# A change to a kernel

A Trainium2 kernel in Tile. Each change is traced through the code before it is run; then its result is given, and at the end why.

## The inputs

From the reference program:

~~~python
D_MODEL = 1024
BATCH = 1
SEQ = 256
DEPTH = 1
CHUNK = 64
Q_BLOCK = 128
ROPE_THETA = 500000.0
EPS = 1e-6
NEG = -1e30
MLA_HEADS = 8
MLA_Q_LORA = 384
MLA_KV_LORA = 256
MLA_NOPE = 64
MLA_ROPE = 32
MLA_V = 64
DSA_HEADS = 8
DSA_HEAD_DIM = 64
DSA_ROT = DSA_HEAD_DIM // 4
IDX_HEADS = 8
IDX_DIM = 64
IDX_ROT = IDX_DIM // 4
DSA_TOPK_MAX = 256
N_GROUPS = 8
EXPERTS_PER_GROUP = 4
N_EXPERTS = N_GROUPS * EXPERTS_PER_GROUP
EXPERT_FF = 256
TOPK_IN_GROUP = 2
IN_SIZES = (
    MLA_Q_LORA,
    MLA_KV_LORA,
    MLA_ROPE,
    DSA_HEADS * DSA_HEAD_DIM,
    DSA_HEADS * DSA_HEAD_DIM,
    DSA_HEADS * DSA_HEAD_DIM,
    IDX_HEADS * IDX_DIM,
    IDX_DIM,
    IDX_HEADS,
    D_MODEL,
    D_MODEL,
)
IN_WIDTH = sum(IN_SIZES)
kernel_name = 'hybrid_mla_dsa_hier_moe_block'
_drawn_inputs = setup_inputs
def setup_inputs(seed: int = 0) -> dict:
    key = jax.random.key(seed)
    ks = jax.random.split(key, 20)
    f32 = jnp.float32
    L = DEPTH
    def dense(k, shape, fan_in):
        return jax.random.normal(k, shape, f32) * (fan_in ** -0.5)
    def gain(k, shape):
        return 1.0 + 0.05 * jax.random.normal(k, shape, f32)
    return {
        'x': jax.random.normal(ks[0], (BATCH, SEQ, D_MODEL), f32),
        'norm_mix_g': gain(ks[1], (L, D_MODEL)),
        'w_in': dense(ks[2], (L, D_MODEL, IN_WIDTH), D_MODEL),
        'mla_q_norm_g': gain(ks[3], (L, MLA_Q_LORA)),
        'w_uq': dense(ks[4], (L, MLA_Q_LORA, MLA_HEADS * (MLA_NOPE + MLA_ROPE)), MLA_Q_LORA),
        'mla_kv_norm_g': gain(ks[5], (L, MLA_KV_LORA)),
        'w_uk': dense(ks[6], (L, MLA_KV_LORA, MLA_HEADS * MLA_NOPE), MLA_KV_LORA),
        'w_uv': dense(ks[7], (L, MLA_KV_LORA, MLA_HEADS * MLA_V), MLA_KV_LORA),
        'w_o_a': dense(ks[8], (L, MLA_HEADS * MLA_V, D_MODEL), MLA_HEADS * MLA_V),
        'w_o_b': dense(ks[9], (L, DSA_HEADS * DSA_HEAD_DIM, D_MODEL), DSA_HEADS * DSA_HEAD_DIM),
        'w_out': dense(ks[10], (L, D_MODEL, D_MODEL), D_MODEL),
        'norm_ffn_g': gain(ks[11], (L, D_MODEL)),
        'w_router_group': dense(ks[12], (L, D_MODEL, N_GROUPS), D_MODEL),
        'b_router_group': 0.01 * jax.random.normal(ks[13], (L, N_GROUPS), f32),
        'w_router_expert': dense(ks[14], (L, D_MODEL, N_EXPERTS), D_MODEL),
        'b_router_expert': 0.01 * jax.random.normal(ks[15], (L, N_EXPERTS), f32),
        'w_gate': dense(ks[16], (L, N_EXPERTS, D_MODEL, EXPERT_FF), D_MODEL),
        'w_up': dense(ks[17], (L, N_EXPERTS, D_MODEL, EXPERT_FF), D_MODEL),
        'w_down': dense(ks[18], (L, N_EXPERTS, EXPERT_FF, D_MODEL), EXPERT_FF),
        'final_norm_g': gain(ks[19], (D_MODEL,)),
    }
def setup_inputs(seed=0):
    import zlib
    import numpy as np
    out = dict(_drawn_inputs(seed))
    spreads = {}
    factors = {'mla_q_norm_g': 5.627,
     'mla_kv_norm_g': 3.59,
     'b_router_group': 18.985,
     'b_router_expert': 59.188,
     'norm_ffn_g': 2.952}
    for name, (base, spread) in spreads.items():
        noise = np.random.default_rng([zlib.crc32(name.encode()), seed]).standard_normal(out[name].shape)
        drawn = base * np.exp(spread * noise) if base else spread * noise
        out[name] = __import__('jax').numpy.asarray(drawn.astype(out[name].dtype))
    for name, factor in factors.items():
        out[name] = (out[name] * factor).astype(out[name].dtype)
    return out
~~~

## The kernel

This version passes the check below. Parts that the changes do not touch are left out, as marked.

~~~python
import math
from contextlib import ExitStack
import numpy as np
import concourse.bass as bass
import concourse.tile as tile
from concourse import mybir
from concourse._compat import with_exitstack
F32 = mybir.dt.float32
F32R = mybir.dt.float32r
I32 = mybir.dt.int32
AF = mybir.ActivationFunctionType
ALU = mybir.AluOpType
AX = mybir.AxisListType
PSUM = bass.MemoryType.PSUM
S, D = 256, 1024
KT = D // 128
EPS = 1e-6
NEG = -1e30
TAKEN = -3e38
NG, EPG, NE = 8, 4, 32
HEAT = 4
CAP = 32
GRP = EPG * CAP
TOPK = 64
PER_GROUP = 3 * EPG
RING = 4
COLS = {"mla": (0, 744), "idx": (744, 512), "qb": (1256, 512), "kb": (1768, 512), "vb": (2280, 512),
        "ga": (2792, 1024), "gb": (3816, 1024)}
GIVEN = ((0, 672), (2720, 2792), (2208, 2720), (672, 1184), (1184, 1696), (1696, 2208), (2792, 4840))
def slab_plan():
    plan, off = {}, 0
    def add(name, kind, arg, n):
        nonlocal off
        plan.setdefault(name, []).append((off, n, kind, arg))
        off += 128 * n
    def proj(name, c0, w, nks):
        k = 0
        for nk in nks:
            add(name, "w_in", (k, nk, c0, w), nk * w)
            k += nk
    proj("mla", *COLS["mla"], (1, 1, 2, 2, 2))
    proj("idx", *COLS["idx"], (4, 4))
# ... lines 43 to 60 left out
def block_kernel(ctx: ExitStack, tc: tile.TileContext, a, out, cap=CAP):
    nc = tc.nc
    plan, _ = slab_plan()
    cp = ctx.enter_context(tc.tile_pool(name="cp", bufs=1))
    rp = ctx.enter_context(tc.tile_pool(name="rp", bufs=1))
    wk = ctx.enter_context(tc.tile_pool(name="wk", bufs=2))
    psA = ctx.enter_context(tc.tile_pool(name="psA", bufs=4, space=PSUM))
    psT = ctx.enter_context(tc.tile_pool(name="psT", bufs=1, space=PSUM))
    psS = ctx.enter_context(tc.tile_pool(name="psS", bufs=2, space=PSUM))
    def after(i, j):
        tc.add_manual_dep(i.ins, j.ins.name, nosync, reason="the latter goes first")
    nosync = mybir.DependencyInfo(mybir.DependencyClass.NoSync, mybir.DependencyReason.DATA)
    def shaped(v, shape):
        if len(shape) == 3:
            v = v.rearrange("p (a b) -> p a b", b=shape[2])
        elif len(shape) == 4:
            v = v.rearrange("p (a b c) -> p a b c", b=shape[2], c=shape[3])
        elif len(shape) == 5:
            v = v.rearrange("p (a b c d) -> p a b c d", b=shape[2], c=shape[3], d=shape[4])
        return v
    first = {}
    def at(place, shape, dt=F32R, name="r"):
        n = int(np.prod(shape[1:]))
        t = rp.tile([128, 2048], dt, tag=place,
                    name=name)
        return shaped(t[:, :n], shape)
    def pa(name="a"):
        return psA.tile([128, 512], F32, tag="a", name=name)
    t_turn = [0]
    def pt(name="t", which=None):
        if which is None:
            which = t_turn[0] = 1 - t_turn[0]
        return psT.tile([128, 512], F32, tag=f"t{which}", name=name)
    def pss(name="s"):
        return psS.tile([128, 512], F32, tag="s", name=name)
    def bc(ap, n, axis=1):
        p, m = ap.shape
        return ap[:, None, :].to_broadcast([p, n, m]) if axis == 1 else ap[:, :, None].to_broadcast([p, m, n])
    warm = cp.tile([128, 1], F32, name="warm")
    nc.gpsimd.memset(warm, 1.0)
    nc.scalar.activation(warm, warm, AF.Sqrt)
    zeros = wk.tile([128, 512], mybir.dt.bfloat16, tag="b2", name="zeros", bufs=3)
    nc.vector.memset(zeros, 0.0)
    warmth = p = pss()
    for _ in range(6):
        nc.tensor.matmul(p, zeros[:, :128], zeros, start=True, stop=True)
    ident = cp.tile([128, 128 + 21], F32, name="ident")
    nc.sync.dma_start(ident, a["idg"])
# ... lines 109 to 114 left out
    cst = cp.tile([128, a["cst"].shape[1] - 448], F32, name="cst")
    early = wk.tile([128, 768], F32, tag="early", name="early", bufs=1)
    def load_consts():
        nc.sync.dma_start(early[:, 0:448], a["cst"][:, 0:448])
        nc.sync.dma_start(cst, a["cst"][:, 448:])
# ... lines 120 to 125 left out
    slot = cst[:, 264:296]
# ... lines 127 to 129 left out
    ident_r = cp.tile([128, 128], F32R, name="ident_r")
    nc.gpsimd.tensor_copy(ident_r, ident)
    slabs = []
    order = [p for nm in ("mla", "idx", "vb", "uq", "ukv", "qb", "kb") for p in plan[nm]]
# ... lines 134 to 136 left out
    for off, n, _, _ in order + plan["w_out"][0::2] + plan["w_out"][1::2]:
        slabs.append((a["w_att"][off:off + 128 * n].rearrange("(p n) -> p n", n=n), n))
    n_att = len(slabs)
    for i in range(NG * PER_GROUP):
        off = i * 128 * 2048
        slabs.append((a["w_moe"][off:off + 128 * 2048].rearrange("(p n) -> p n", n=2048), 2048))
    ring = [f"G{i}" for i in range(RING)]
    ahead = ["C1", "B3"]
# ... lines 145 to 149 left out
    while len(where) < n_last:
        where.append(where[-n_ring])
    fin_at = where[-n_ring]
    where += where[1 - n_ring:5 - n_ring]
    ob_at, scr_at = where[5 - n_ring - 4:7 - n_ring - 4]
    before = [max((i for i in range(j) if where[i] == where[j]), default=-1) for j in range(len(slabs))]
    def may_issue(j, cur):
        if j < n_att:
            return j <= max(cur, len(ahead) - 1) + RING
        if before[j] < n_att:
            free = {"S0": 0, "S1": 0, "H0": -4}.get(where[j], -1 - RING)
            return before[j] < issued[0] and cur >= n_att + free
        return before[j] < cur
    issued, tiles, loads = [0, n_att], {}, {}
    def issue(j):
        ap, n = slabs[j]
        tiles[j] = at(where[j], [128, n], F32, f"w{j}")
        cuts = (0, 1024, n) if j >= len(slabs) - 3 else (0, n)
        for c0, c1 in zip(cuts, cuts[1:]):
            d = loads[j] = nc.sync.dma_start(tiles[j][:, c0:c1], ap[:, c0:c1])
        if where[j] in first:
            tc.add_manual_dep(d.ins, first[where[j]].name, nosync, reason="order of a place's holders")
        if n_att <= j < n_att + 2:
            after(d, loads[10])
        first[where[j]] = d.ins
    w_r = shaped(early[:, 448:], [128, KT, 40])
    b_r = cp.tile([128, 40], F32, name="b_r")
    def load_routing():
        nc.sync.dma_start(early[:, 448:], a["w_r"])
        nc.sync.dma_start(b_r, a["b_r"].to_broadcast([128, 40]))
        nc.gpsimd.tensor_mul(w_r, w_r, bc(g_ffn, 40, axis=2))
    nxt, g_fin = [0], []
    def take():
        j = nxt[0]
        nxt[0] += 1
        for i, end in enumerate((n_att, len(slabs))):
            while issued[i] < end and may_issue(issued[i], j):
                issue(issued[i])
                issued[i] += 1
                if issued[0] == 3 and i == 0:
                    load_consts()
                if issued[0] == n_att and i == 0:
                    load_routing()
                if i and issued[1] == len(slabs) - 4:
                    g_fin.append(at(fin_at, [128, D], F32, "g_fin"))
                    nc.sync.dma_start(g_fin[0], a["g_fin"].to_broadcast([128, D]))
        return j, tiles.pop(j)
    splits = []
    def split(src, gs=None, place=None):
        n = src.shape[-1]
        if place is None:
            place = f"S{len(splits) % 3}"
            splits.append(place)
        t = at(place, [128, 2, 1024])
        hi, lo = t[:, 0, :n], t[:, 1, :n]
        if gs is None:
            first[place] = nc.scalar.copy(hi, src).ins
            nc.vector.tensor_sub(lo, src, hi.bitcast(F32))
            return hi, lo
        w = n // gs.shape[1]
        for i in range(gs.shape[1]):
            cs = slice(i * w, (i + 1) * w)
            made = evac_g(hi[:, cs], lo[:, cs], src[:, cs], gs[:, i:i + 1])
            first[place] = made[0].ins
            if len(splits) == 1:
                after(made[0], his[0])
                after(made[1], scaled[0])
            if len(splits) == 3:
                his.append(made[0])
        return hi, lo
    def split_late(src, gs=None):
        if not halves:
            halves.extend(t[:, i] for t in [at(f"S{z}", [128, 2, 2, 512]) for z in range(2)] for i in range(2))
        hi, lo = (halves[0][:, z] for z in range(2))
        halves.append(halves.pop(0))
        if gs is None:
            nc.scalar.copy(hi, src)
            nc.vector.tensor_sub(lo, src, hi.bitcast(F32))
        else:
            evac_g(hi, lo, src, gs)
        return hi, lo
    halves = []
    def evac(hi, lo, ps, place=None):
        i = nc.scalar.copy(hi, ps)
        if place:
            first[place] = i.ins
        return i, nc.vector.tensor_sub(lo, ps, hi.bitcast(F32))
    def evac_g(hi, lo, ps, g):
        return nc.scalar.mul(hi, ps, g), nc.vector.scalar_tensor_tensor(lo, ps, g, hi.bitcast(F32), op0=ALU.mult,
                                                                        op1=ALU.subtract)
    def mm3(out_, lh, ll, rh, rl, start, stop):
        i = nc.tensor.matmul(out_, lh, rh, start=start, stop=False)
        nc.tensor.matmul(out_, lh, rl, start=False, stop=False)
        nc.tensor.matmul(out_, ll, rh, start=False, stop=stop)
        return i
    def heat(bank, n):
        m = ident_r.bitcast(mybir.dt.bfloat16)
        for _ in range(n):
            nc.tensor.matmul(bank[:, 256:], m[:, :128], m, start=True, stop=True)
    row_halves = slice(0, 64), slice(64, 128)
    def mm3_pair(both, start, stop):
        for l, r, s0, s1 in ((1, 3, start, False), (1, 4, False, False), (2, 3, False, stop)):
            for ops in both:
                nc.tensor.matmul(ops[0], ops[l], ops[r], start=s0, stop=s1)
    scr_turn = [0]
    def sumsq(src, n, dst, scr=None):
        if scr is None:
            scr_turn[0] = 1 - scr_turn[0]
            scr = wk.tile([128, 512], mybir.dt.bfloat16, tag=f"gt{scr_turn[0]}", name="scr", bufs=1)[:, :n]
        return nc.scalar.activation(scr, src, AF.Square, accum_out=dst)
    eps = cp.tile([128, 1], F32, name="eps")
    nc.gpsimd.memset(eps, EPS)
    def early_root(part, n, tag):
        v = wk.tile([128, 2], F32, tag=tag + "v", name=tag + "v")
        nc.vector.tensor_scalar(v[:, 0:1], part, 1.0 / n, EPS, op0=ALU.mult, op1=ALU.add)
        nc.vector.tensor_scalar(v[:, 1:2], v[:, 0:1], -0.5, None, op0=ALU.mult)
        return v[:, 0:1], v[:, 1:2]
    def inv_root(part, n, tag, early=None, r=None, steps_=False):
        v, half = early or (eps, -0.5 * EPS)
        t = wk.tile([128, 2], F32, tag=tag + "t", name=tag + "t")
        r = wk.tile([128, 1], F32, tag=tag + "r", name=tag + "r") if r is None else r
        nc.scalar.activation(t[:, 0:1], part, AF.Sqrt, bias=v, scale=1.0 / n)
        def rest():
            nc.vector.tensor_scalar(t[:, 1:2], part, -0.5 / n, half, op0=ALU.mult, op1=ALU.add)
            yield
            nc.vector.reciprocal(r, t[:, 0:1])
            yield
            nc.vector.scalar_tensor_tensor(t[:, 0:1], r, t[:, 1:2], r, op0=ALU.mult, op1=ALU.mult)
            yield
            nc.vector.scalar_tensor_tensor(r, t[:, 0:1], 1.5, r, op0=ALU.add, op1=ALU.mult)
            yield
        if steps_:
            return rest()
        for _ in rest():
            pass
        return r
    hT_h, hT_l = at("H0", [128, KT, S]), at("H1", [128, KT, S])
    scaled, his = [], []
    r1 = cp.tile([128, 2, 3], F32, name="r1")
    def x_turned(t):
        for q in range(2):
            p = pt()
            for k in range(4):
                c = (4 * q + k) * 128
                i = nc.tensor.transpose(p[:, k * 128:(k + 1) * 128], x[:, t, c:c + 128], ident)
            if t == 0:
                for _ in range((1, 5)[q]):
                    after(nc.tensor.matmul(warmth, zeros[:, :128], zeros, start=True, stop=True), i)
            sl = (slice(None), slice(4 * q, 4 * q + 4), slice(t * 128, (t + 1) * 128))
            i, j = evac(hT_h[sl], hT_l[sl], p.rearrange("p (k q) -> p k q", k=4))
            his.append(i)
            scaled.append(j)
    def normed(t):
        ss = wk.tile([128, 2], F32, tag="ss0", name="ss0")
        for h in range(2):
            after(sumsq(x[:, t, h * 512:(h + 1) * 512], 512, ss[:, h:h + 1]), his[-1])
        inv_root(ss[:, 1:2], D, "n0", early_root(ss[:, 0:1], D, "n0"), r1[:, t, 0:1])
        nc.vector.tensor_scalar(r1[:, t, 1:2], r1[:, t, 0:1], 0.125, None, op0=ALU.mult)
        nc.vector.tensor_scalar(r1[:, t, 2:3], r1[:, t, 0:1], 0.5, None, op0=ALU.mult)
    def project(nslabs, w, lhs, g=None):
# ... lines 310 to 315 left out
        for _ in range(nslabs):
            j, raw = take()
            nk = raw.shape[1] // w
            step = max(1, 1024 // w)
            for k0 in range(0, nk, step):
                m = min(step, nk - k0)
                hi, lo = split(raw[:, k0 * w:(k0 + m) * w], None if g is None else g[:, k:k + m])
                for t in range(2):
                    ts = slice(t * 128, (t + 1) * 128)
                    for kk in range(m):
                        for b in range(2 if w > 512 else 1):
                            cs = slice(kk * w + 512 * b, kk * w + (w if b else min(w, 512)))
                            first_ = k + kk == 0
                            i = mm3(out_[t][b], lh[:, k + kk, ts], ll[:, k + kk, ts], hi[:, cs], lo[:, cs],
                                    first_ and (b == 0 or t == 0), k + kk == total - 1 and (b == 0 or t == 1))
                            if b and first_:
                                if t:
                                    tc.add_manual_dep(i.ins, opened.ins.name, nosync, reason="a bank's first product")
# ... lines 334 to 336 left out
    def rope(v, cos, sin, nh, rot):
        hf = rot // 2
        m = wk.tile([128, 2, 256], F32, tag="b2", name="m", bufs=3)
        m1, m2 = (shaped(m[:, z, :nh * rot], [128, nh, rot]) for z in range(2))
        nc.vector.tensor_mul(m1, v, bc(cos, nh))
        nc.vector.tensor_mul(m2, v, bc(sin, nh))
        nc.vector.tensor_sub(v[:, :, :hf], m1[:, :, :hf], m2[:, :, hf:])
        nc.vector.tensor_add(v[:, :, hf:], m1[:, :, hf:], m2[:, :, :hf])
    H = (hT_h, hT_l)
    qiT = at("Q0", [128, 2, 4, S])
    kiT = at("T2", [128, 2, S])
    wi = cp.tile([128, 2, 8], F32, name="wi")
    bias = wk.tile([128, 2, 256], F32R, tag="b3", name="bias", bufs=1)
    e0 = at("E0", [128, 2048], F32)
    kpe = cp.tile([128, 2, 32], F32, name="kpe")
# ... lines 352 to 354 left out
    def staged():
        st_turn[0] = 1 - st_turn[0]
        return e0[:, 768 * st_turn[0]:768 * st_turn[0] + 768]
    def transposed4(st, t, tT, place=None):
        ts = slice(t * 128, (t + 1) * 128)
        p = pt()
        for c in range(4):
            nc.tensor.transpose(p[:, c * 128:(c + 1) * 128], st[:, c * 128:(c + 1) * 128], ident)
        evac(tT[:, 0, :, ts], tT[:, 1, :, ts], p.rearrange("p (c q) -> p c q", c=4), place)
    def indexer_heads(acc):
        for t in range(2):
            st = staged()
            nc.scalar.mul(st[:, 0:512], acc[t][0], r1[:, t, 0:1])
            rope(st[:, :512].rearrange("p (h d) -> p h d", d=64)[:, :, :16], cos_b[:, t], sin_b[:, t], 8, 16)
            transposed4(st, t, qiT)
    def indexer_key(st, t):
        nc.vector.tensor_scalar(wi[:, t], st[:, 736:744], float(np.float32(8 ** -0.5)), 0.125, op0=ALU.mult,
                                op1=ALU.mult)
        rope(st[:, 672:688].rearrange("p (h d) -> p h d", h=1), cos_b[:, t], sin_b[:, t], 1, 16)
        ts = slice(t * 128, (t + 1) * 128)
        k2 = shaped(e0[:, 1920:], [128, 2, 64])
        nc.vector.tensor_copy(k2, bc(st[:, 672:736], 2))
        p = pt()
        nc.tensor.transpose(p[:, :128], k2.rearrange("p a b -> p (a b)"), ident)
        evac(kiT[:, 0, ts], kiT[:, 1, ts], p[:, :128])
    def select(j):
        nk = 128 * (j + 1)
        per = 512 // nk
        qs = slice(j * 128, (j + 1) * 128)
        sc = e0[:, 1664:1920] if j else e0[:, 1536:1664]
        for h0 in range(0, 4, per):
            p = [pss() for _ in range(2)]
            for i in range(per):
                mm3_pair([(p[z][:, i * nk:(i + 1) * nk], qiT[ps_, 0, h0 + i, qs], qiT[ps_, 1, h0 + i, qs],
                           kiT[ps_, 0, :nk], kiT[ps_, 1, :nk]) for z, ps_ in enumerate(row_halves)], True, True)
            for z in range(2):
                rl = wk.tile([128, 512], F32, tag="b2", name="rl", bufs=3)
                nc.scalar.activation(rl, p[z], AF.Relu)
                for i in range(per):
                    h = 4 * z + h0 + i
                    nc.vector.scalar_tensor_tensor(sc, rl[:, i * nk:(i + 1) * nk], wi[:, j, h:h + 1],
                                                   adm[:, 256 - nk:] if h == 0 else sc, op0=ALU.mult, op1=ALU.add)
        for r in range(TOPK // 8):
            m8 = wk.tile([128, 8], F32, tag="m8", name="m8")
            nc.vector.max(out=m8, in_=sc)
            nc.vector.match_replace(out=sc, in_to_replace=m8, in_values=sc, imm_value=TAKEN)
        nc.vector.tensor_scalar(bias[:, j, :nk], sc, -2e38, NEG, op0=ALU.is_gt, op1=ALU.mult)
    def latents(acc):
        csb = []
        for t in range(2):
# ... lines 405 to 407 left out
            ss = wk.tile([128, 2], F32, tag="ckss", name="ckss")
            rs = []
            for c, n, z in ((0, 384, 0), (384, 256, 1)):
                sumsq(st[:, c:c + n], n, ss[:, z:z + 1])
                rs.append(inv_root(ss[:, z:z + 1], n, f"c{z}"))
            nc.vector.tensor_copy(kpe[:, t], st[:, 640:672])
            rope(kpe[:, t:t + 1], cos_a[:, t], sin_a[:, t], 1, 32)
            nc.vector.tensor_scalar(st[:, 0:384], st[:, 0:384], rs[0], None, op0=ALU.mult)
            nc.vector.tensor_scalar(st[:, 384:640], st[:, 384:640], rs[1], None, op0=ALU.mult)
            csb.append(st)
        for c0, n, dst in ((0, 2, cqT[:, :, 0:2]), (2, 1, cqT[:, :, 2:3]), (3, 2, ckT)):
            p = pt()
# ... lines 420 to 427 left out
    def quad_of(place, u):
        v = at(place, [128, 2, 4, S])
        i = nc.gpsimd.tensor_copy(v[96:98, 0], bc(arows[96:98, 256 * u:256 * u + 256], 4))
        nc.gpsimd.tensor_scalar(v[96:98, 1], bc(adm[96:98], 4), 0.0, None, op0=ALU.mult)
        first[place] = i.ins
        return v
    def heads96(stg, t, quads):
        ts = slice(t * 128, (t + 1) * 128)
        for q4, v in enumerate(quads):
            p = pt()
            for i in range(4):
                h = q4 * 4 + i
                nc.tensor.transpose(p[:96, i * 128:(i + 1) * 128], stg[:, h * 96:(h + 1) * 96], ident)
            evac(v[:96, 0, :, ts], v[:96, 1, :, ts], p[:96].rearrange("p (c q) -> p c q", c=4))
    vs = at("V0", [128, 2, 2, 512], F32)
    def values(acc, v, normal=False):
        for t in range(2):
            if normal:
                nc.scalar.mul(v[:, t], acc[t][0], r1[:, t, 0:1])
            else:
                nc.scalar.copy(v[:, t], acc[t][0])
        return v
    def dsa_heads(acc, tT, z, place):
        for t in range(2):
            st = staged()
            nc.scalar.mul(st[:, :512], acc[t][0], r1[:, t, z:z + 1])
            rope(st[:, :512].rearrange("p (h d) -> p h d", d=64)[:, :, :16], cos_b[:, t], sin_b[:, t], 8, 16)
            transposed4(st, t, tT, place)
    turn = [1]
    def attend(quad, scores, v, oT, op):
        turn[0] = 1 - turn[0]
        place = f"T{turn[0]}"
        PT = at(place, [128, 4, 3, 128], F32)
        for j, h0, n in ((0, 0, 4), (1, 0, 2), (1, 2, 2)):
            nk = 128 * (j + 1)
            p = pss()
            for i in range(n):
                scores(p[:, i * nk:(i + 1) * nk], 4 * quad + h0 + i, j, nk)
            nm = wk.tile([128, 4], F32, tag="nm", name="nm")[:, :n]
            nc.vector.tensor_reduce(nm, p.rearrange("p (h k) -> p h k", h=n), axis=AX.X, op=ALU.max, negate=True)
            P = wk.tile([128, 512], F32, tag="b2", name="P", bufs=3)
            sm = wk.tile([128, 4], F32, tag="sm", name="sm")[:, :n]
            for i in range(n):
                nc.scalar.activation(P[:, i * nk:(i + 1) * nk], p[:, i * nk:(i + 1) * nk], AF.Exp,
                                     bias=nm[:, i:i + 1], scale=1.0, accum_out=sm[:, i:i + 1])
            rs = wk.tile([128, 4], F32, tag="rs", name="rs")[:, :n]
            nc.vector.reciprocal(rs, sm)
            for i in range(n):
                nc.vector.tensor_scalar(P[:, i * nk:(i + 1) * nk], P[:, i * nk:(i + 1) * nk], rs[:, i:i + 1], None,
                                        op0=ALU.mult)
            tp = pt()
            for b in range(4):
                nc.tensor.transpose(tp[:, b * 128:(b + 1) * 128], P[:, b * 128:(b + 1) * 128], ident)
            if j == 0:
                first[place] = nc.scalar.copy(PT[:, :, 0], tp.rearrange("p (h q) -> p h q", h=4)).ins
            else:
                nc.scalar.copy(PT[:, h0:h0 + 2, 1:3], tp.rearrange("p (h b q) -> p h b q", h=2, b=2))
            yield
        o = pss("o")
        for c in range(2):
            for b in range(2):
                for i in range(2):
                    r = slice(64 * i, 64 * i + 64)
                    h = 2 * c + i
                    nc.tensor.matmul(o[r, c * 256 + 128 * b:(c + 1) * 256], v[:, b, 64 * (4 * quad + h):][:, :64],
                                     PT[:, h, 0:2] if b == 0 else PT[:, h, 2], start=b == 0, stop=b == 1)
        evac(oT[:, 0, 2 * quad:2 * quad + 2], oT[:, 1, 2 * quad:2 * quad + 2], o.rearrange("p (c q) -> p c q", c=2), op)
        yield
    def attend_pairs(quad, v, oT, op):
        turn[0] = 1 - turn[0]
        place = f"T{turn[0]}"
        PT = at(place, [128, 4, 3, 128], F32)
        for j in range(2):
            nk = 128 * (j + 1)
            qs = slice(j * 128, (j + 1) * 128)
            p = [pss()[:, :2 * nk] for _ in range(2)]
            for z in range(2):
                nc.tensor.matmul(p[z].rearrange("p (h k) -> p h k", h=2), ident_r, bc(bias[:, j, :nk], 2), start=True,
                                 stop=False)
            for i in range(2):
                h = 2 * quad + i
                mm3_pair([(p[z][:, i * nk:(i + 1) * nk], qbT[r, 0, h, qs], qbT[r, 1, h, qs], kbT[r, 0, h, :nk],
                           kbT[r, 1, h, :nk]) for z, r in enumerate(row_halves)], False, i == 1)
            for z in range(2):
                nm = wk.tile([128, 4], F32, tag="nm", name="nm")[:, :2]
                nc.vector.tensor_reduce(nm, p[z].rearrange("p (h k) -> p h k", h=2), axis=AX.X, op=ALU.max, negate=True)
                if j or not z:
                    P = wk.tile([128, 512], F32, tag="b2", name="P", bufs=3)
                Pz = P[:, 256 * z:256 * z + 256] if j == 0 else P
                sm = wk.tile([128, 4], F32, tag="sm", name="sm")[:, :2]
                for i in range(2):
                    nc.scalar.activation(Pz[:, i * nk:(i + 1) * nk], p[z][:, i * nk:(i + 1) * nk], AF.Exp,
                                         bias=nm[:, i:i + 1], scale=1.0, accum_out=sm[:, i:i + 1])
                rs = wk.tile([128, 4], F32, tag="rs", name="rs")[:, :2]
                nc.vector.reciprocal(rs, sm)
                for i in range(2):
                    nc.vector.tensor_scalar(Pz[:, i * nk:(i + 1) * nk], Pz[:, i * nk:(i + 1) * nk], rs[:, i:i + 1], None,
                                            op0=ALU.mult)
                if z == 0 or j:
                    tp = pt()
                for b in range(2 * (j + 1)):
                    c = 256 * z + 128 * b if j == 0 else 128 * b
                    nc.tensor.transpose(tp[:, c:c + 128], P[:, c:c + 128], ident)
                if j:
                    nc.scalar.copy(PT[:, 2 * z:2 * z + 2, 1:3], tp.rearrange("p (h b q) -> p h b q", h=2, b=2))
                elif z:
                    first[place] = nc.scalar.copy(PT[:, :, 0], tp.rearrange("p (h q) -> p h q", h=4)).ins
            yield
        o = pss("o")
        for c in range(2):
            for b in range(2):
                for i in range(2):
                    r = slice(64 * i, 64 * i + 64)
                    h = 2 * quad + 4 * c + i
                    nc.tensor.matmul(o[r, c * 256 + 128 * b:(c + 1) * 256], v[:, b, 64 * h:64 * h + 64],
                                     PT[:, 2 * c + i, 0:2] if b == 0 else PT[:, 2 * c + i, 2], start=b == 0, stop=b == 1)
        evac(oT[:, 0, quad::2], oT[:, 1, quad::2], o.rearrange("p (c q) -> p c q", c=2), op)
        yield
    def steps(g, n):
        with tc.high_priority(400):
            for _ in range(n):
                next(g, None)
    def scores_a(p, h, j, nk):
        qs = slice(j * 128, (j + 1) * 128)
        q, k = qa[h // 4], ka[h // 4]
        mm3(p, q[:98, 0, h % 4, qs], q[:98, 1, h % 4, qs], k[:98, 0, h % 4, :nk], k[:98, 1, h % 4, :nk], True, True)
    issue(0)
    issued[0] = 1
    nc.sync.dma_start(x[:, 1], xv[:, 1])
    with tc.high_priority():
        x_turned(0)
    x_turned(1)
    acc_m = project(5, 744, H, g_mix)
    for t in range(2):
        normed(t)
    nc.sync.dma_start(arows[96:98], a["arows"])
    latents(acc_m)
    acc = project(2, 512, H, g_mix)
    accv = project(2, 512, H, g_mix)
    indexer_heads(acc)
    vb = values(accv, vs[:, 1], True)
    qa = [quad_of("B0", 0), quad_of("B2", 0)]
    ka = [quad_of("B1", 1), quad_of("B3", 1)]
    accq = project(2, 768, (cqT[:, 0], cqT[:, 1]), g_q)
    for t in range(2):
        st = staged()
        nc.scalar.mul(st[:, :512], accq[t][0], float(np.float32(96 ** -0.5)))
        nc.scalar.mul(st[:, 512:], accq[t][1], float(np.float32(96 ** -0.5)))
        rope(st.rearrange("p (h d) -> p h d", d=96)[:, :, 64:96], cos_a[:, t], sin_a[:, t], 8, 32)
        heads96(st, t, qa)
    select(0)
    acck = project(1, 512, (ckT[:, 0], ckT[:, 1]), g_kv)
    for t in range(2):
        st = staged()
        sv = st.rearrange("p (h d) -> p h d", d=96)
        nc.scalar.copy(sv[:, :, :64], acck[t][0].rearrange("p (h d) -> p h d", d=64))
        nc.vector.tensor_copy(sv[:, :, 64:96], bc(kpe[:, t], 8))
        heads96(st, t, ka)
    select(1)
    acck = project(1, 512, (ckT[:, 0], ckT[:, 1]), g_kv)
    va = values(acck, vs[:, 0])
    oaT = at("Q0", [128, 2, 4, S])
    A = [attend(quad, scores_a, va, oaT, "Q0") for quad in range(2)]
    acc = project(2, 512, H, g_mix)
    steps(A[0], 3)
    qbT = at("C0", [128, 2, 4, S])
    dsa_heads(acc, qbT, 1, "C0")
    steps(A[1], 1)
    steps(A[0], 1)
    acc = project(2, 512, H, g_mix)
    steps(A[1], 2)
    kbT = at("C1", [128, 2, 4, S])
    dsa_heads(acc, kbT, 0, "C1")
    steps(A[1], 1)
    obT = at("C1", [128, 2, 4, S])
    B = [attend_pairs(quad, vb, obT, "C1") for quad in range(2)]
    steps(B[0], 2)
    steps(B[1], 1)
    steps(B[0], 1)
    steps(B[1], 2)
    def project_late(nslabs, lhs, banks, g=None):
        lh, ll = lhs
        total, k = 4 * nslabs, 0
        for _ in range(nslabs):
            j, raw = take()
            for kk in range(4):
                hi, lo = split_late(raw[:, kk * 512:(kk + 1) * 512], None if g is None else g[:, k:k + 1])
                for t in range(2):
                    ts = slice(t * 128, (t + 1) * 128)
                    mm3(banks[t], lh[:, k, ts], ll[:, k, ts], hi, lo, k == 0, k == total - 1)
                k += 1
        return banks
    y = at("B3", [128, 2, D], F32)
    yT = []
    def parted(h, t):
        p = pt()
        for f in range(4):
            c = (4 * h + f) * 128
            nc.tensor.transpose(p[:, f * 128:(f + 1) * 128], y[:, t, c:c + 128], ident)
        hi, lo = (yT[-1][:, z, :, t * 128:(t + 1) * 128] for z in range(2))
        v = p.rearrange("p (f q) -> p f q", f=4)
        nc.scalar.mul(hi, v, 0.5)
        nc.vector.scalar_tensor_tensor(lo, v, 0.5, hi.bitcast(F32), op0=ALU.mult, op1=ALU.subtract)
    acc = []
    def out_product(t, h, kk, k, hi, lo):
        ts = slice(t * 128, (t + 1) * 128)
        mm3(acc[2 * t + h], yT[kk][:, 0, k, ts], yT[kk][:, 1, k, ts], hi, lo, kk == 0 and k == 0, kk == 1 and k == 3)
    def out_half(h, kk):
        j, raw = take()
        for k in range(4):
            hi, lo = split_late(raw[:, k * 512:(k + 1) * 512])
            for t in range(2):
                out_product(t, h, kk, k, hi, lo)
    for oT in (oaT, obT):
        for h in range(2):
            banks = project_late(2, H, [pa() for _ in range(2)], g_mix)
            hs = slice(512 * h, 512 * h + 512)
            gt = []
            for t in range(2):
                gt.append(wk.tile([128, 512], F32, tag=f"gt{t}", name="gt", bufs=1))
                tanh = nc.scalar.activation(gt[t], banks[t], AF.Tanh, scale=r1[:, t, 2:3])
            banks = project_late(1, (oT[:, 0], oT[:, 1]), [pa() for _ in range(2)])
            if oT is obT:
                yT.append(at(("Q0", "H0")[h], [128, 2, 4, S]))
            for t in range(2):
                if oT is oaT:
                    nc.vector.scalar_tensor_tensor(y[:, t, hs], gt[t], 1.0, banks[t], op0=ALU.add, op1=ALU.mult)
                    continue
                nc.vector.scalar_tensor_tensor(gt[t], gt[t], 1.0, banks[t], op0=ALU.add, op1=ALU.mult)
                nc.vector.tensor_add(y[:, t, hs], gt[t], y[:, t, hs])
                parted(h, t)
    after(nc.scalar.activation(warm, ones[:, :1], AF.Sqrt), tanh)
    x2 = x
    ss2 = cp.tile([128, 2, 3], F32, name="ss2")
    x2T = {}
    lgp = []
    r2 = cp.tile([128, 2], F32, name="r2")
    def sm(shape, name):
        n = int(np.prod(shape[1:]))
        return shaped(cp.tile([128, n], F32, name=name), shape)
    def added(c0, n, t, ps):
        cs = slice(c0, c0 + n)
        nc.vector.tensor_add(x2[:, t, cs], ps, x[:, t, cs])
    def squared(c0, n, t, i):
        sumsq(x2[:, t, c0:c0 + n], n, ss2[:, t, i:i + 1])
    def turned(k0, n, t, m):
# ... lines 674 to 678 left out
        if k0 % 4 == 0:
            x2T[key] = (wk.tile([128, 4, 128], F32, tag="b3", name="x2T", bufs=1) if key == (0, 0) else
                        wk.tile([128, 4, 128], F32, tag="b2", name="x2T", bufs=3))
        pv, dst = p.rearrange("p (k q) -> p k q", k=4), x2T[key][:, k0 % 4:k0 % 4 + n]
        def kept():
            nc.scalar.copy(dst[:, :m], pv[:, :m])
            if m < n:
                nc.vector.tensor_copy(dst[:, m:], pv[:, m:n])
        return kept
    def logits(k0, n, t):
        if k0 == 0:
            lgp.append(pss())
        for k in range(k0, k0 + n):
            nc.tensor.matmul(lgp[t][:, :40], x2T[t, k // 4][:, k % 4], w_r[:, k], start=(k == 0), stop=(k == KT - 1))
    lg = cp.tile([128, 2, 40], F32, name="lg")
# ... lines 694 to 699 left out
    def chosen(t):
# ... lines 701 to 709 left out
        yield
        nc.vector.scalar_tensor_tensor(shaped(el[:, t], [128, NG, EPG]), bc(other[:, t], EPG, axis=2), NEG,
                                       shaped(lg[:, t, NG:], [128, NG, EPG]), op0=ALU.mult, op1=ALU.add)
        yield
# ... lines 714 to 721 left out
    P_and_hT = wk.tile([128, 768], F32, tag="early", name="P", bufs=1)
    P_ = shaped(P_and_hT[:, :4 * GRP], [128, 2, 2, GRP])
    hT_ = shaped(P_and_hT[:, 4 * GRP:], [128, EPG, 2, CAP])
    Pr = wk.tile([128, 2, GRP], F32, tag="P0", name="Pr", bufs=1)
    def place_of(t, cum):
        nc.vector.scalar_tensor_tensor(place[:, t], cum, 1.0, sel[:, t], op0=ALU.add, op1=ALU.mult)
    def slots(grp, t, eng):
        dst = P_[:, grp % 2, t].rearrange("p (e s) -> p e s", e=EPG)
        nc.vector.tensor_tensor(dst, bc(slot, EPG), bc(place[:, t, EPG * grp:EPG * grp + EPG], CAP, axis=2),
                                op=ALU.is_equal)
        yield
        eng.tensor_scalar(Pr[:, t], P_[:, grp % 2, t], r2[:, t:t + 1], None, op0=ALU.mult)
        yield
    def placed(t, cum):
        place_of(t, cum)
        yield
        yield from slots(0, t, nc.vector)
    tokens = [wk.tile([128, 4, GRP], F32, tag=f"gt{z}", name="tok", bufs=1) for z in range(2)]
    def gather(c, t, p):
        for k in range(4 * c, 4 * c + 4):
            kk = k - 4 * c
            nc.tensor.matmul(p[:, kk * GRP:(kk + 1) * GRP], x2[:, t, k * 128:(k + 1) * 128], Pr[:, t],
                             start=(t == 0 and kk == 0), stop=(t == 1 and kk == 3))
    def kept_tokens(c, p):
        nc.vector.tensor_mul(tokens[c], p.rearrange("p (k s) -> p k s", k=4), bc(g_ffn[:, 4 * c:4 * c + 4], GRP, axis=2))
    OA = [[None, None], [None, None]]
    def residual(i):
        t, h, c = i // 4, i // 2 % 2, i % 2
        if c == 0:
            OA[t][h] = pa("OA")
        c0 = 256 * c
        nc.tensor.matmul(OA[t][h][:, c0:c0 + 256], ident, x2[:, t, h * 512 + c0:h * 512 + c0 + 256], start=c == 0,
                         stop=False)
    acc += [pa() for _ in range(4)]
    acc = [acc[i] for i in (0, 2, 1, 3)]
# ... lines 757 to 765 left out
    def last_product(t, k):
        out_product(t, 1, 1, k, *last[k])
# ... lines 768 to 786 left out
    def in_turn(*chains):
        chains = list(chains)
        while chains:
            chains = [c for c in chains if next(c, chains) is not chains]
    in_turn(inv_root(ss2[:, 0, 1:2], D, "n20", early[0], r2[:, 0:1], True))
    squared(512, 512, 1, 1)
    kept = turned(4, 4, 1, 4)
    logits(4, 4, 0)
    kept()
    cums = [pt("cum") for _ in range(2)]
    in_turn(inv_root(ss2[:, 1, 1:2], D, "n21", early[1], r2[:, 1:2], True), chosen(0))
    logits(4, 4, 1)
    residual(0)
    residual(1)
    heat(lgp[0], 6)
    nc.tensor.matmul(cums[0][:, :NE], tri, sel[:, 0], start=True, stop=True)
    nc.tensor.matmul(cums[1][:, :NE], ones, sel[:, 0], start=True, stop=False)
    residual(2)
    residual(3)
# ... lines 806 to 808 left out
    gx = [pss("gx") for _ in range(2)]
    nc.tensor.matmul(cums[1][:, :NE], tri, sel[:, 1], start=False, stop=True)
    heat(lgp[0], 3)
    gather(0, 0, gx[0])
# ... lines 813 to 820 left out
    def weigh():
# ... lines 822 to 825 left out
        for t in range(2):
            nc.scalar.activation(ge[:, t], gl[:, t], AF.Exp, bias=neg[:, 0, t:t + 1], accum_out=wg[:, t:t + 1])
            nc.scalar.activation(wts[:, t], el[:, t], AF.Exp, bias=neg[:, 1, t:t + 1])
        for t in range(2):
            nc.vector.scalar_tensor_tensor(wts[:, t], wts[:, t], 1.0, sel[:, t], op0=ALU.mult, op1=ALU.mult,
# ... lines 831 to 835 left out
    plb = wk.tile([128, 2, 256], F32R, tag="b3", name="pl", bufs=1)
    flag = cp.tile([1, 1], I32, name="flag")
    def places(grp):
        p = pss("pl")
        for t in range(2):
            nc.tensor.matmul(p[:, t * 128:(t + 1) * 128], P_[:, grp % 2, t], ident, start=True, stop=True)
        for t in range(2):
            nc.tensor.matmul(p[:, 256:256 + EPG], P_[:, grp % 2, t], wts[:, t, EPG * grp:EPG * grp + EPG],
# ... lines 844 to 847 left out
        def kept():
            pl = plb[:, grp % 2]
            nc.scalar.copy(pl, p[:, :256])
            ws = wk.tile([128, 1], F32, tag="ws", name="ws")
            scr = wk.tile([128, EPG], F32, tag="wsx", name="wsx")
            nc.vector.scalar_tensor_tensor(scr, p[:, 256:256 + EPG], 1.0, own, op0=ALU.mult, op1=ALU.mult, accum_out=ws)
            pls[grp] = pl, ws
            if grp == 0:
                most = sm([128, 1], "most")[:1]
                nc.vector.tensor_reduce(most, p[:1, 272:272 + NE], axis=AX.X, op=ALU.max)
                nc.vector.tensor_scalar(flag, most, float(cap), None, op0=ALU.is_gt)
# ... lines 859 to 861 left out
    def gate_up(n, c, w):
# ... lines 863 to 865 left out
        G = Gss[n]
        for kk in range(0, 4, 2):
            for z in range(2):
                for o in range(2):
                    nc.tensor.matmul(G[quarters[2 * z + o], :256], tokens[c][:, kk + o, CAP * e:CAP * e + CAP],
                                     w[:, (kk + o) * 512 + z * 256:(kk + o) * 512 + (z + 1) * 256],
                                     start=(c == 0 and kk == 0), stop=(c == 1 and kk == 2))
        def kept():
            Gs = wk.tile([128, 256], F32, tag="b2", name="Gs", bufs=3)
            nc.scalar.copy(Gs, G[:, :256])
            Gss[n] = G, Gs
        return kept
    def hidden(n):
        grp, e = divmod(n, EPG)
        G, Gs = Gss.pop(n)
        HT = G[:, 256:384]
        for f in range(2):
            nc.tensor.matmul(HT[:, f * 64:(f + 1) * 64], Gs[:, f * 128:(f + 1) * 128], fold, start=True, stop=True)
        hv = HT.rearrange("p (f z s) -> p f z s", f=2, z=2)
        hT = hT_[:, e]
        def kept():
            nc.scalar.activation(hT, hv[:, :, 0], AF.Silu)
            nc.vector.tensor_mul(hT, hv[:, :, 1], hT)
            if n == NE - 1:
                nc.scalar.activation(warm, ones[:, :1], AF.Sqrt)
        return kept
    Ys = {}
    def down(grp, q, w, between=None):
# ... lines 894 to 899 left out
        Y = Ys[grp, q][:, :256]
        wv = w.rearrange("p (f e c) -> p f e c", f=2, e=EPG)
        for f in range(2):
            for e in range(EPG):
                nc.tensor.matmul(Y[quarters[e]], hT_[:, e, f], wv[:, f, e], start=f == 0, stop=f == 1)
            if f == 0 and between:
                between()
    def combine(grp, q0, n):
        h, c0, w = q0 // 2, 256 * (q0 % 2), 256 * n
        pl, ws = pls[grp]
        hi, lo = (wk.tile([128, 512], F32R, tag="b2", name="ysb", bufs=3)[:, :w] for _ in range(2))
        evac_g(hi, lo, Ys[grp, q0][:, :w], ws)
        def scatter():
            for v in (hi, lo):
                for t in range(2):
                    nc.tensor.matmul(OA[t][h][:, c0:c0 + w], pl[:, t * 128:(t + 1) * 128], v, start=False,
                                     stop=grp == NG - 1 and q0 > 0 and v is lo,
                                     skip_group_check=grp == NG - 1 and q0 == 3)
        return scatter
    def dense():
# ... lines 920 to 963 left out
        fs = wk.tile([128, 2, 2], F32, tag="fs", name="fs")
# ... lines 965 to 971 left out
    fs = wk.tile([128, 2, 3], F32, tag="fs", name="fs")
    ob = at(ob_at, [128, 2, D], F32)
    scr = at(scr_at, [128, 4, 512], F32)
    def final_part(t, c0, n, i):
        h, cs = c0 // 512, slice(c0 % 512, c0 % 512 + n)
        sumsq(OA[t][h][:, cs], n, fs[:, t, i:i + 1], scr[:, 2 * t + h, cs])
        nc.vector.tensor_mul(ob[:, t, c0:c0 + n], OA[t][h][:, cs], g_fin[0][:, c0:c0 + n])
    with in_order, tc.manual_schedule(engines={mybir.EngineType.Activation, mybir.EngineType.DVE}):
        for grp in range(NG):
# ... lines 981 to 984 left out
            for e in range(EPG):
                n = EPG * grp + e
                gate_up(n, 0, take()[1])
                if grp == NG - 1 and e:
                    if e == 1:
                        idle_bank = pss("heat")
# ... lines 991 to 993 left out
                elif todo:
                    todo.pop(0)()
                kept = gate_up(n, 1, take()[1])
                if grp == NG - 1 and e:
                    heat(idle_bank, HEAT)
                if n == 0:
                    weigh()
                kept()
                if e == 0 and todo:
                    todo.pop(0)()
                if n == 1:
                    for i in range(4, 8):
# ... lines 1006 to 1016 left out
            for q in range(4):
                down(grp, q, take()[1])
                if q % 2:
                    todo.append(combine(grp, q - 1, 2))
        def between():
            if q < 2:
                heat(idle_bank, HEAT)
            if scatter:
                scatter()
# ... lines 1026 to 1038 left out
    with tc.manual_schedule(engines={mybir.EngineType.Activation, mybir.EngineType.DVE}):
        roots = []
        for t in range(2):
            sumsq(OA[t][1], 512, fs[:, t, 2:3], scr[:, 2 * t + 1])
            roots.append(inv_root(fs[:, t, 2:3], D, f"nf{t}", early[t], rf[:, t:t + 1], True))
        for t in range(2):
            in_turn(roots[t])
# ... lines 1046 to 1050 left out
    for i in asked:
        if i.ins.engine == mybir.EngineType.SP:
            after(i, loads[len(slabs) - 1])
    with tc.If(many[0] > 0):
        dense()
def layouts(inputs):
# ... lines 1057 to 1065 left out
    for parts in plan.values():
        for off, n, kind, (k0, nk, c0, wd) in parts:
            blk = w[kind][k0 * 128:(k0 + nk) * 128, c0:c0 + wd].reshape(nk, 128, wd).transpose(1, 0, 2)
            w_att[off:off + 128 * n] = blk.reshape(-1)
    w_moe = np.empty((NG, PER_GROUP, 128, 2048), np.float32)
# ... lines 1071 to 1087 left out
    for c0, rot in ((256, 32), (384, 16)):
        hf = rot // 2
        inv = f32(500000.0) ** (-np.arange(hf, dtype=f32) * f32(2.0) / f32(rot))
        ang = pos[:, None] * inv[None, :].astype(f32)
        for z, fn in enumerate((np.cos, np.sin)):
            tb = fn(ang).astype(f32)
            tb = np.concatenate([tb, tb], axis=1).reshape(2, 128, rot).transpose(1, 0, 2).reshape(128, 2 * rot)
# ... lines 1095 to 1108 left out
_INS = ("x", "cst", "arows", "idg", "w_att", "w_r", "b_r", "g_fin", "w_moe")
def kernel(**inputs):
    import concourse.bacc as _bacc
    from concourse.bass_utils import run_bass_kernel_spmd as _run
    nc = _bacc.Bacc("TRN2", target_bir_lowering=False, num_devices=1, dynamic_dma_scratch_size=512)
    laid = layouts(inputs)
    arrays = {f"in_{n}": np.ascontiguousarray(laid[n]) for n in _INS}
    aps = {n: nc.dram_tensor(f"in_{n}", laid[n].shape, F32, kind="ExternalInput").ap() for n in _INS}
    out = nc.dram_tensor("out_0", (S, D), F32, kind="ExternalOutput").ap()
    with tile.TileContext(nc, schedule_with_timeline_sim=True) as tc:
        block_kernel(tc, aps, out)
    r = _run(nc, [arrays], core_ids=[0])
    return r.results[0]["out_0"].reshape(1, S, D)
~~~

## The check

Each version is built for the chip and then run in the instruction-level simulator with its race detector on. The run must end, and the outputs must be finite and agree with the reference within bounds. A version can fail by a data race, a semaphore race, a deadlock, NaN or inf, wrong values, a read of memory that it has not written, or a refusal by the build. The simulator fills memory that was never written with NaN and refuses most reads of bytes that still belong to an earlier tile. Tile gives a tile its slot at its first write; tiles of one tag take their slots in the order in which the code first writes them, while other ready work may be reordered; a deadlock over slots is found when the kernel is built.

## Change 1, to the kernel above

~~~diff
--- before.py
+++ after.py
@@ -247,10 +247,14 @@
         for _ in range(n):
             nc.tensor.matmul(bank[:, 256:], m[:, :128], m, start=True, stop=True)
     row_halves = slice(0, 64), slice(64, 128)
-    def mm3_pair(both, start, stop):
+    def mm3_pair(both, start, stop, behind=None):
         for l, r, s0, s1 in ((1, 3, start, False), (1, 4, False, False), (2, 3, False, stop)):
             for ops in both:
-                nc.tensor.matmul(ops[0], ops[l], ops[r], start=s0, stop=s1)
+                i = nc.tensor.matmul(ops[0], ops[l], ops[r], start=s0, stop=s1)
+                if behind:
+                    after(i, behind)
+                behind = i
+        return behind
     scr_turn = [0]
     def sumsq(src, n, dst, scr=None):
         if scr is None:
@@ -502,12 +506,12 @@
             qs = slice(j * 128, (j + 1) * 128)
             p = [pss()[:, :2 * nk] for _ in range(2)]
             for z in range(2):
-                nc.tensor.matmul(p[z].rearrange("p (h k) -> p h k", h=2), ident_r, bc(bias[:, j, :nk], 2), start=True,
-                                 stop=False)
+                i_ = nc.tensor.matmul(p[z].rearrange("p (h k) -> p h k", h=2), ident_r, bc(bias[:, j, :nk], 2), start=True,
+                                      stop=False)
             for i in range(2):
                 h = 2 * quad + i
-                mm3_pair([(p[z][:, i * nk:(i + 1) * nk], qbT[r, 0, h, qs], qbT[r, 1, h, qs], kbT[r, 0, h, :nk],
-                           kbT[r, 1, h, :nk]) for z, r in enumerate(row_halves)], False, i == 1)
+                i_ = mm3_pair([(p[z][:, i * nk:(i + 1) * nk], qbT[r, 0, h, qs], qbT[r, 1, h, qs], kbT[r, 0, h, :nk],
+                           kbT[r, 1, h, :nk]) for z, r in enumerate(row_halves)], False, i == 1, i_)
             for z in range(2):
                 nm = wk.tile([128, 4], F32, tag="nm", name="nm")[:, :2]
                 nc.vector.tensor_reduce(nm, p[z].rearrange("p (h k) -> p h k", h=2), axis=AX.X, op=ALU.max, negate=True)
~~~

### Trace

1. The diff, hunk by hunk.
 - Hunk 1, `mm3_pair`: a new parameter `behind=None`; each matmul result is bound to a local `i`; `after(i, behind)` is called if `behind` is set; `behind = i` follows; the last matmul is returned. Operands, start and stop flags are untouched.
 - Hunk 2a, `attend_pairs`: the two bias matmuls into `p[0]` and `p[1]` (tag `s` of `psS`, two banks) are bound to `i_`.
 - Hunk 2b, `attend_pairs`: `mm3_pair` gets `i_` as its last argument and its return replaces `i_`.
 No tile, tag, semaphore, shape or index is added.

2. Direction of the new edge. `def after(i, j)` is `tc.add_manual_dep(i.ins, j.ins.name, nosync, reason="the latter goes first")`. So `after(i, behind)` places `i` behind `behind`. The kept call `after(d, loads[10])` passes a new instruction first and an old one second, the same way round. In `mm3_pair`, `behind` was always traced before `i`. Every new edge therefore points backwards in code order.

3. Names and types. `after` is a local of `block_kernel`, defined before `mm3_pair`. It looks up `nosync` when called, and that name is bound on the next line. `nc.tensor.matmul` returns something with `.ins`, since `x_turned` passes a matmul result to `after` and `mm3` returns one used as `i.ins`. Does `if behind:` misread such a value? It is an ordinary instruction handle, and `None` is the only empty value supplied. A falsy handle would merely omit edges, leaving the former program.

4. Shadowing. Inside `mm3_pair`, `i` is a fresh local. In `attend_pairs` the loop variable `i` feeds `h = 2 * quad + i` and `i == 1`; the new name there is `i_`, which does not touch it. The comprehension still uses `i * nk` with `i` = 0 and 1. `i_` is assigned in `for z in range(2)` before its first use.

5. First trip by hand: quad 0, j = 0, nk = 128. `p[0]` and `p[1]` are 256-column views of two banks. Order traced: bias0 (p0, start), bias1 (p1, start), so `i_` = bias1. Call i = 0: m1 p0 behind bias1, m2 p1 behind m1, m3 p0 behind m2, m4 p1, m5 p0, m6 p1, returned. Call i = 1: m7 p0 behind m6, up to m12 p1 with stop. That is twelve edges in a single line. bias0 has no manual edge before m1, so can m1 overtake it? m1 writes columns 0:128 of p0, which bias0 wrote, and the tracked write-after-write holds m1 behind it.

6. Could a NoSync edge stand in for an edge that needs a semaphore? Every adjacent pair alternates banks: bias1 to m1 is p1 to p0, m1 to m2 is p0 to p1, m6 to m7 is p1 to p0. Such pairs share no written bytes, and both sides only read SBUF. Same-bank pairs such as m1 and m3 are two apart, keep the tracked dependency, and receive no manual edge. Both ends are on TensorE, and the Trainium skill's TensorE page states that matmuls start and complete in program order. No needed wait is replaced.

7. Middle and last trips. quad 0, j = 1, nk = 256: each bank is filled to 512 columns, i = 0 writing 0:256 and i = 1 writing 256:512, again with twelve edges. quad 1, j = 1 is the same with h = 2 and 3. The chain begins anew at each j because `i_` is reassigned by the bias loop. No edge crosses a yield, so the interleaving `steps(B[0], 2)`, `steps(B[1], 1)` is not tied across generators.

8. `select` calls `mm3_pair` without `behind`. j = 0: per = 4, one h0, four calls of six matmuls, five edges each. j = 1: per = 2, h0 = 0 and 2. Calls are not linked to one another, but the same bank's successive `start=True` groups stay ordered as before: Tile orders accesses within a bank, and per bank the traced order is start, middle, stop, next start. The bits cleared by a second start belong to a finished group whose data stays.

9. Does the chain close a cycle over the two `s` slots? In `select`, the first matmul on p1 needs the second slot, and the second matmul on p0 now waits for it. The slot's former holder is released by its readers, for h0 = 2 the Relu of the earlier `p[1]`. That Relu depends on the earlier calls only, not on the new p0. In `attend_pairs`, bias1 already claims p1's slot before any product, and its former holder (an earlier `p` or `o`) is read by `reduce`, `Exp` or `evac` traced before. Each body finishes its reads of `p` before the yield. `warmth`, which holds an `s` slot, is last written in `x_turned(0)`, far earlier. No holder waits on a later chain.

10. Row tiles. `row_halves` puts z = 0 on partitions 0:64 and z = 1 on 64:128, two row tiles. The Trainium skill's PSUM page warns that different row tiles must not write one bank together. p0 receives only z = 0 products and p1 only z = 1 products; the chain alternates m1 and m2 on separate banks. When an `o` tile shifts which bank p0 lands in, the engine readers of the previous holder stand between. The full-height bias matmuls use both row halves, so they do not run beside either as a separate tile. This closes.

11. Numerics. Flags and operands are identical, and accumulation within each bank keeps the same order: bias, high·high, high·low, low·high. The values are unchanged. PSUM and SBUF growth is nil.

12. Priority. `steps` wraps the traces in `tc.high_priority(400)`, and all chained members of one body carry that priority. The printed `manual_schedule` blocks name Activation and DVE and come later, with no `mm3_pair` call printed in them. The left-out parts of `project` and `latents` lie outside these chains.

13. Weighing. No race, slot cycle or changed value was found. The riskiest point is the second-bank matmul now gating the first bank's next product, closed by the backward direction of every edge and by the readers traced before each new `pss()` pair. The small remainder is the builder's handling of extra NoSync edges. The forecast is a pass.

Verdict before the run: it passes the check (chance of passing: 95 in 100).

### Result

The version deadlocked.

~~~text
DeadlockException: Deadlock detected!
Tile w51_1971 (needed by I-1972, InstDMACopy from kernel.py::169) is waiting for a slot of tag 'H1' of pool 'rp' (bufs=1); all of that tag's slots are held by r_98.
Tile w59_2400 (needed by I-2401, InstDMACopy from kernel.py::169) is waiting for a slot of tag 'V1' of pool 'rp' (bufs=1); all of that tag's slots are held by w35_1939.
Tile w57_2358 (needed by I-2359, InstDMACopy from kernel.py::169) is waiting for a slot of tag 'N0' of pool 'rp' (bufs=1); all of that tag's slots are held by w33_1935.
Tile w58_2385 (needed by I-2386, InstDMACopy from kernel.py::169) is waiting for a slot of tag 'N1' of pool 'rp' (bufs=1); all of that tag's slots are held by w34_1937.
Tile w40_1949 (needed by I-1950, InstDMACopy from kernel.py::169) is waiting for a slot of tag 'V0' of pool 'rp' (bufs=1); all of that tag's slots are held by r_109.
Tile w60_2418 (needed by I-2419, InstDMACopy from kernel.py::169) is waiting for a slot of tag 'T2' of pool 'rp' (bufs=1); all of that tag's slots are held by w36_1941.
Tile w61_2433 (needed by I-2434, InstDMACopy from kernel.py::169) is waiting for a slot of tag 'B1' of pool 'rp' (bufs=1); all of that tag's slots are held by w37_1943.
Tile w68_2564 (needed by I-2565, InstDMACopy from kernel.py::169) is waiting for a slot of tag 'B0' of pool 'rp' (bufs=1); all of that tag's slots are held by w44_1957.
Tile w41_1951 (needed by I-1952, InstDMACopy from kernel.py::169) is waiting for a slot of tag 'C0' of pool 'rp' (bufs=1); all of that tag's slots are held by r_1065.
Tile w62_2445 (needed by I-2446, InstDMACopy from kernel.py::169) is waiting for a slot of tag 'B2' of pool 'rp' (bufs=1); all of that tag's slots are held by w38_1945.
Tile w69_2579 (needed by I-2580, InstDMACopy from kernel.py::169) is waiting for a slot of tag 'S2' of pool 'rp' (bufs=1); all of that tag's slots are held by w45_1959.
[cut]
~~~

## Trying a fix

The message is cut and its printed lines name only slab loads waiting on `rp` places. V0's `r_109` is likely `vs`, C0's `r_1065` likely `qbT`; both are read in `attend_pairs`, so the stall sits there. `steps(B[0], 1)` traces quad 0's `o` before quad 1's j = 1. Its `evac` writes `obT` in C1, so it waits for `kbT`'s last products, which are quad 1's. Meanwhile `o` keeps one of two `s` slots and `p[0]` takes the other. Formerly `p[0]` finished and freed its slot for `p[1]`. Now `after(i, behind)` puts `p[0]`'s products behind `p[1]`'s bias matmul, closing a cycle. Both `p` banks must be free of that `o`. Tracing quad 1's j = 1 first supplies this and keeps every edge; `select` meets no such holder.

~~~diff
--- before.py
+++ after.py
@@ -607,7 +607,7 @@
     B = [attend_pairs(quad, vb, obT, "C1") for quad in range(2)]
     steps(B[0], 2)
+    steps(B[1], 2)
+    steps(B[0], 1)
     steps(B[1], 1)
-    steps(B[0], 1)
-    steps(B[1], 2)
     def project_late(nslabs, lhs, banks, g=None):
         lh, ll = lhs
~~~

All four score pairs now precede both `o` tiles in tag `s`, so each pair follows holders whose readers need nothing from the new pair. Every `kbT` read is traced before `obT`'s first write. Each generator still takes three steps, and the order of `P`, `tp` and `PT` tiles is unchanged; no space is added. Quad 0's `PT` lives longer, but T0 and T1 are separate. A hidden second cycle through left-out lines is the remaining risk, and it is small. Chance of passing: 90 in 100.

The patched version passed the check.

The run confirms that tracing quad 1's j = 1 scores before quad 0's `o` removes the deadlock; the patched version was not run on a chip. It cures the fault for the check and keeps all of change 1. It gives up quad 0's value products ahead of quad 1's j = 1 scores. The names given to `r_109` and `r_1065` are guesses. The printed lines of the message name neither tag `s` nor place C1; the code shows the cycle through them, and the passing run bears it out.

## Why change 1 failed

The rule stands under "The check": a tile gets its slot at its first write, and tiles of one tag are first written in code order, while other ready work may be reordered. Two tiles traced as a pair need not hold slots together. Before the change, that freedom protected `attend_pairs`: `p[0]` could be computed, read and released, and `p[1]` could take its slot, with `o` still waiting.

On a chip. The build stops while the instructions are being ordered, so no program exists and nothing reaches a chip.

The trace in hindsight. Step 9 went wrong, though it asked the right question. It wrote that "bias1 already claims p1's slot before any product", taking code order for a dependency: before the change, nothing held `p[0]`'s products behind `p[1]`'s bias. It then counted the former holder `o` as safe because its `evac` was "traced before", without asking whether that `evac` could run. "No holder waits on a later chain" is therefore false.

Step 7 noted the interleaving and dismissed it because no manual edge crosses a yield, but the `s` slots and C1 cross it. Step 13 rested on the same error, treating backward edges and readers traced earlier as proof against a slot cycle. Step 8's reason, "Tile orders accesses within a bank", is also too strong: two TensorE accesses to one bank within one tile get queue order only. That did not cause this failure. The counts of twelve and five edges stand.

To carry over. When an order edge makes work on one tile wait for the first write of a later tile of the same tag, check that both tiles can hold slots at once, and follow each earlier holder's reader to the slot of the tile it writes, especially where that place's old tile still has readers traced later.
